# A change to a kernel

A Trainium2 kernel in Tile. Each change is traced through the code before it is run; then its result is given, and at the end why.

## The inputs

From the reference program:

~~~python
D_MODEL = 2048
BATCH = 1
SEQ = 256
DEPTH = 1
DEC_BATCH = 8
DEC_SEQ = 8
PAST_LEN = 2048
PAGE_SIZE = 128
MIX_WIDTH = D_MODEL
C_CONV = MIX_WIDTH // 2
CONV_WIDTH = 31
RWKV_HEAD_DIM = 64
RWKV_WIDTH = MIX_WIDTH - C_CONV
RWKV_HEADS = RWKV_WIDTH // RWKV_HEAD_DIM
DECAY_LORA = 96
A_LORA = 96
GATE_LORA = 256
N_RWKV_COLS = 3 * RWKV_WIDTH + DECAY_LORA + A_LORA + GATE_LORA
N_IN_COLS = 2 * C_CONV + N_RWKV_COLS
N_MEM = 256
XA_HEADS = 4
XA_HEAD_DIM = D_MODEL // XA_HEADS
D_FF = 11 * D_MODEL // 4
FFN_CONV_WIDTH = 3
RMS_EPS = 1e-6
LN_EPS = 1e-5
GN_EPS = 64e-5
kernel_name = 'hymba_conformer_rwkv7_convffn_xattn_step'
~~~

The reference program's inputs, by name, type and shape:

~~~text
x_prompt: float32 [1, 256, 2048]
x_sample: float32 [8, 8, 2048]
cache_mem_k: float32 [1, 8, 256, 4, 512]
cache_mem_v: float32 [1, 8, 256, 4, 512]
state_conv: float32 [1, 8, 30, 1024]
state_shift: float32 [1, 8, 3520]
state_wkv: float32 [1, 8, 16, 64, 64]
state_ffn: float32 [1, 8, 2, 11264]
mem_prompt: float32 [1, 256, 2048]
norm_mix_pre: float32 [1, 2048]
w_in: float32 [1, 2048, 5568]
conv_dw: float32 [1, 31, 1024]
conv_dw_b: float32 [1, 1024]
conv_ln_g: float32 [1, 1024]
conv_ln_b: float32 [1, 1024]
rwkv_mu: float32 [1, 3520]
w0: float32 [1, 1024]
w_lora: float32 [1, 96, 1024]
a0: float32 [1, 1024]
a_lora: float32 [1, 96, 1024]
g_lora: float32 [1, 256, 1024]
k_k: float32 [1, 1024]
k_a: float32 [1, 1024]
r_k: float32 [1, 1024]
ln_x_g: float32 [1, 1024]
ln_x_b: float32 [1, 1024]
w_out: float32 [1, 2048, 2048]
norm_mix_post: float32 [1, 2048]
norm_xa_pre: float32 [1, 2048]
norm_mem: float32 [1, 2048]
w_q: float32 [1, 2048, 2048]
w_k: float32 [1, 2048, 2048]
w_v: float32 [1, 2048, 2048]
w_o: float32 [1, 2048, 2048]
norm_xa_post: float32 [1, 2048]
norm_ffn_pre: float32 [1, 2048]
w_up: float32 [1, 2048, 11264]
ffn_dw: float32 [1, 3, 11264]
ffn_dw_b: float32 [1, 11264]
w_down: float32 [1, 5632, 2048]
norm_ffn_post: float32 [1, 2048]
~~~

## The kernel

This version passes the check below. Parts that the changes do not touch are left out, as marked.

~~~python
import math
from contextlib import ExitStack
import concourse.bass as bass
import concourse.tile as tile
from concourse import mybir
from concourse.masks import make_identity
from concourse._compat import with_exitstack
F32 = mybir.dt.float32
F16 = mybir.dt.float16
U8 = mybir.dt.uint8
AF = mybir.ActivationFunctionType
ALU = mybir.AluOpType
AX = mybir.AxisListType
PSUM = bass.MemoryType.PSUM
P = 128
NPR = 256
NB = 8
NT = 8
NS = NB * NT
T = NPR + NS
D = 2048
KD = D // P
# ... lines 23 to 25 left out
KF = FF // P
CW = 31
SX = 32.0
SW = 1024.0
INV = 1.0 / (SX * SW)
C1 = -0.5 * math.exp(-0.5)
RING = 1024
AHEAD = 1200
PRI = 3000
LAT = 1.2
CLAT = 20.0
# ... lines 37 to 53 stand in the diff
    id16 = cst.tile([P, P], F16, name="id16")
    V.tensor_copy(id16, ident)
    ones = cst.tile([P, P], F32, name="ones")
    V.memset(ones, 1.0)
    bones = cst.tile([P, P], F32, name="bones")
# ... lines 59 to 63 left out
    V.tensor_tensor(dsel, ident[:, 0:64], ident[:, 64:128], ALU.add)
# ... lines 65 to 68 left out
    LM = cst.tile([P, 7, 64], F16, name="LM")
    bmask = cst.tile([P, NB], F32, name="bmask")
    EM = cst.tile([P, 64], U8, name="EM")
    RM = cst.tile([P, 330], F16, name="RM")
# ... lines 73 to 76 left out
        G.affine_select(out=t, in_=t, compare_op=ALU.is_ge, fill=0.0, base=base, pattern=pattern, channel_multiplier=cm)
    vr = tc.alloc_tile_pool(name="vr", bufs=1)
    with tc.tile_pool(name="mk", bufs=1) as mk:
# ... lines 80 to 94 left out
        V.tensor_tensor(bmask, bm[:, 0], bm[:, 1], ALU.add)
# ... lines 96 to 107 left out
    vD_names = ["norm_mix_pre", "norm_mix_post", "norm_xa_pre", "norm_mem", "norm_xa_post", "norm_ffn_pre", "norm_ffn_post"]
    vR_names = ["conv_ln_g", "conv_ln_b", "conv_dw_b", "w0", "a0", "k_k", "k_a", "r_k", "ln_x_g", "ln_x_b"]
# ... lines 110 to 112 left out
    cdw = cst.tile([P, 8, CW], F32, name="cdw")
    stR = cst.tile([P, NB, 26], F32, name="stR")
    stL = cst.tile([96, NB, 2], F32, name="stL")
    def wpiece(src, k0, nk, segs):
        n = sum(c for _, c in segs) * nk
        with tc.high_priority(offset=AHEAD):
            raw = ring.tile([P, RING], F32, tag="raw", bufs=3, name="raw")
# ... lines 120 to 124 left out
            hi = ring.tile([P, RING], F16, tag="whi", bufs=3, name="whi")
# ... lines 126 to 129 left out
    def dense_steps(psum, src, KT, segs, mts, op, N, evac):
        tot = sum(c for _, c in segs)
        nk = RING // tot
        while KT % nk:
            nk -= 1
        accs = [psum.tile([P, 512], F32, tag="acc", name="acc", **({"bufs": 2} if psum is psA else {})) for _ in mts]
        for k0 in range(0, KT, nk):
            hi, lo = wpiece(src, k0, nk, segs)
            for mi, (sg, off, w) in enumerate(mts):
                base = sum(c for _, c in segs[:sg]) * nk
                for k in range(nk):
                    c = base + k * segs[sg][1] + off
                    kt = k0 + k
                    xh, xl = op(kt)
                    st = kt == 0
                    mm(accs[mi][:w, :N], hi[:, c:c + w], xh, st, False)
                    mm(accs[mi][:w, :N], hi[:, c:c + w], xl, False, False)
                    mm(accs[mi][:w, :N], lo[:, c:c + w], xh, False, kt == KT - 1)
                    yield
                if k0 + nk == KT:
                    r_ = evac(mi, accs[mi])
                    if r_ is not None:
                        yield from r_
    def dense(*a):
        for _ in dense_steps(*a):
            pass
    def opn(t):
        return lambda k: (t[:, k, 0, :], t[:, k, 1, :])
    def split(dh, dl, src, scale):
        A.activation(dh, src, AF.Copy, scale=scale)
        V.scalar_tensor_tensor(dl, src, scale, dh, ALU.mult, ALU.subtract)
    def norm_in(pool, psum, loads, gcol, op):
# ... lines 162 to 174 left out
        rs = pool.tile([P, 4], F32, tag="nrs", name="nrs")
# ... lines 176 to 192 left out
    opA = tc.alloc_tile_pool(name="opA", bufs=1, side="right")
    h1 = opA.tile([P, KD, 2, T], F16, tag="h", name="h1")
    rwmix = opA.tile([P, 8, 2, T], F16, name="rwmix")
    cvmix = opA.tile([P, 8, 2, T], F16, name="cvmix")
    cvs = opA.tile([P, 2, T], F32, name="cvs")
# ... lines 198 to 200 left out
            return psA.tile([P, 512], F32, tag="T", bufs=2, name=name)
        with tc.high_priority(offset=3 * AHEAD):
# ... lines 203 to 248 left out
    vD = {nm: vecD[:, 16 * n:16 * n + 16] for n, nm in enumerate(vD_names)}
    vR = {nm: vecR[:, 8 * n:8 * n + 8] for n, nm in enumerate(vR_names)}
# ... lines 251 to 257 left out
    ra = tc.alloc_tile_pool(name="ra", bufs=1, side="right", reuse_waits="tile")
    rb = tc.alloc_tile_pool(name="rb", bufs=2, side="right", reuse_waits="tile")
# ... lines 260 to 264 left out
    for t_ in ABs_ + AMs_ + AMss_ + BDs_:
# ... lines 266 to 269 left out
    def shift(acc, w, st, mu, shi, tag, pool=None):
# ... lines 271 to 298 left out
    def unit(nm, C):
        t_ = rb.tile([C, nm * C], F32, tag="GG" + ("p" if C == P else "s"), name="GG")
# ... lines 301 to 305 left out
        psT = psA.tile([P, 512], F32, tag="T", bufs=2, name="psT")
# ... lines 307 to 356 left out
    streams = []
    def spawn(g_):
        streams.append(Stream(g_))
        return streams[-1]
# ... lines 361 to 372 left out
    def drive(g_):
        for _ in g_:
            while step():
                pass
# ... lines 377 to 379 left out
    def until(cond):
        while not cond():
            idle()
    def join(*ss):
        while not all(s_.done for s_ in ss):
# ... lines 385 to 388 left out
    def sm(t_):
        return t_[:, 256:320].rearrange("p (b e) -> p b e", e=NT)
# ... lines 391 to 394 left out
    def prepare(i, r, k, v):
        c = slice(i, i + 1)
        lw = ra.tile([96, 2, P], F32, tag="lw", name="lw")
        with tc.high_priority(offset=AHEAD):
# ... lines 399 to 409 left out
        ps = etile("pss")
# ... lines 411 to 464 left out
        kt = rb.tile([P, T], F32, tag="kt", name="kt")
# ... lines 466 to 473 left out
        kh = ra.tile([P, 2, NS], F32, tag="kh", name="kh")
# ... lines 475 to 478 left out
        px = etile("px")
# ... lines 480 to 484 left out
        px = etile("px")
# ... lines 486 to 490 left out
        px = etile("px")
# ... lines 492 to 496 left out
    def pair(i, AR, bt, kt, bon, tvkb, ts_, pc):
# ... lines 498 to 549 left out
        _, (XR, SD) = yield from join(inv_, sst_)
# ... lines 551 to 609 left out
        def sample_part():
# ... lines 611 to 616 left out
            for q in range(2):
                G.tensor_tensor(kx[q], ts_[:, 1].unsqueeze(1).broadcast_to([P, 4, P]),
                                bmask[:, 4 * q:4 * q + 4].unsqueeze(2).broadcast_to([P, 4, P]), ALU.mult)
            yield from invert(AMS[:, 0], GGs, 2, 64, 3)
            yield from solve(64, 2, AMS[:, 1:4], GGs, ts_[0:64, 0], from_cache(0), from_cache(1))
            px = mtile("pSn")
            for q in range(2):
                for h in range(2):
                    hc = slice(64 * h, 64 * h + 64)
                    mm(px[hc, q * 256:(q + 1) * 256], ts_[:, 0, hc], kx[q][:, :, hc], True, True, True)
            for q in range(2):
                bq = slice(4 * q, 4 * q + 4)
                SN = ra.tile([P, 4, HD], F32, tag="SN", name="SN")
                V.tensor_tensor(SN, px[:, q * 256:(q + 1) * 256].rearrange("p (b j) -> p b j", j=HD), SD[:, bq], ALU.add)
                for h in range(2):
                    SP.dma_start(O[7][0][bq, 2 * i + h].rearrange("b i j -> i b j"), SN[64 * h:64 * h + 64])
        yield from join(spawn(prompt_part()), spawn(sample_part()))
        Y6 = Y.rearrange("p c (h f) -> p (c h) f", f=HD)
        st = rb.tile([P, 4, 6], F32, tag="st", name="st")
        V.tensor_reduce(st[:, 0, :], Y6, AX.X, ALU.add)
        V.tensor_scalar(st[:, 0, :], st[:, 0, :], 1.0 / HD, None, ALU.mult)
        V.tensor_tensor(Y6, Y6, st[:, 0, :].unsqueeze(2).broadcast_to([P, 6, HD]), ALU.subtract)
        y2 = ra.tile([P, 6, HD], F32, tag="y2", name="y2")
        A.activation(y2, Y6, AF.Square)
        V.tensor_reduce(st[:, 1, :], y2, AX.X, ALU.add)
        V.tensor_scalar(st[:, 2, :], st[:, 1, :], 1.0 / HD, 64e-5, ALU.mult, ALU.add)
        G.tensor_tensor(st[:, 3, :], st[:, 2, :], nhalf[:, 0:6], ALU.pow)
        V.tensor_tensor(Y6, Y6, st[:, 3, :].unsqueeze(2).broadcast_to([P, 6, HD]), ALU.mult)
        gw = ra.tile([P, 2, P], F32, tag="gw", name="gw")
        with tc.high_priority(offset=AHEAD):
            SP.dma_start(gw, I["g_lora"][0][:, i * P:(i + 1) * P].rearrange("(k p) c -> p k c", p=P))
# ... lines 648 to 653 left out
        px = mtile("pYt")
# ... lines 655 to 658 left out
        A.activation(yo, px[:, :T], AF.Identity, bias=vR["ln_x_b"][:, c], scale=vR["ln_x_g"][:, c])
        G.tensor_tensor(yo, yo, bon, ALU.add)
        G.tensor_tensor(yo, yo, g, ALU.mult)
        split(rwmix[:, i, 0, :], rwmix[:, i, 1, :], yo, SX)
    scf = I["state_conv"][0].rearrange("b j c -> (b j) c")
    pasts, tailed = [0], [0]
    def past(sc, GB):
        gs = GB[:, 286:590].rearrange("p (b e) -> p b e", e=38)
        yield 5.0
        px = mtile("pcs")
        for z in range(2):
            turn(px[:, z * 120:(z + 1) * 120], sc[:, z, :], ident[:120, :120])
        A.activation(gs[:, :, 0:30], px[:, 0:240].rearrange("p (b e) -> p b e", e=30), AF.Copy)
        pasts[0] += 1
    def tails(c, GB, gs):
        tl = ra.tile([P, NS], F32, tag="ctl", name="ctl")
        G.tensor_copy(tl.rearrange("p (b e) -> p b e", e=NT), gs[:, :, 30:38])
        yield CLAT
        px = mtile("pco")
        turn(px[0:30, 0:P], GB[:, 256:286], ident)
        turn(px[0:64, P:2 * P], tl, ident)
        co = ra.tile([64, 2, P], F32, tag="co", name="co")
        A.activation(co[0:30, 0, :], px[0:30, 0:P], AF.Copy)
        A.activation(co[:, 1, :], px[0:64, P:2 * P], AF.Copy)
        SP.dma_start(O[2][0, 0][:, c * P:(c + 1) * P], co[0:30, 0, :])
# ... lines 684 to 689 stand in the diff
            gate[mi] = acc
            if mi == 0:
                return
            th = ra.tile([P, T], F32, tag="cth", name="cth")
            A.activation(th, acc[:, :T], AF.Tanh, scale=0.5 * INV)
            ga = ra.tile([P, T], F32, tag="cga", name="cga")
            A.activation(ga, gate[0][:, :T], AF.Copy, scale=0.5 * INV)
            gs = GB[:, 286:590].rearrange("p (b e) -> p b e", e=38)
            until(lambda: pasts[0] > c)
# ... lines 699 to 713 stand in the diff
        for i in range(8):
            while (i // 2, i % 2) not in xs3 or i - hdone[0] > 2:
                yield 0.3
            x_ = xs3[i // 2, i % 2]
            got[i] = yield from prepare(i, x_["r"], x_["k"], x_["v"])
            edone[0] += 1
    def second_stage(par):
        for i in range(par, 8, 2):
            while i not in got:
                yield 0.3
            yield 1.0
            yield from pair(i, *got[i])
            hdone[0] += 1
    def columns(q):
        part = {0: {}, 1: {}}
        def ev(kind, t0):
            def f_(mi, acc):
                t_ = t0 + 2 * q + mi
                until(lambda: edone[0] >= 2 * q + mi - 1)
                part[mi][kind] = shift(acc, P, stR[:, :, t_], vRmu[:, t_:t_ + 1], t_, f"{kind}x")
                if len(part[mi]) == 3:
                    xs3[q, mi] = part[mi]
            return f_
        for kind, t0 in (("k", 8), ("r", 0), ("v", 16)):
# ... lines 738 to 744 stand in the diff
        with tc.high_priority(offset=AHEAD):
            SP.dma_start(sc, scf[:, c * P:(c + 1) * P].rearrange("(a r) c -> r a c", r=120))
        spawn(past(sc, GB))
        yield from dense_steps(psA, w_in, KD, [(c * P, P), (W + c * P, P)], [(0, 0, P), (1, 0, P)], opn(h1), T, conv_evac(c, GB))
    mst = cst.tile([P, 2, 8], F32, name="mst")
    def memo_steps():
        for j in range(2):
            for q in range(4):
                xm = ring.tile([P, RING], F32, tag="raw", bufs=3, name="xm")[:, 0:512]
                SP.dma_start(xm, I["mem_prompt"][0, j * P:(j + 1) * P, q * 512:(q + 1) * 512])
                jk = ring.tile([P, RING], F16, tag="whi", bufs=3, name="xj")[:, 0:512]
                A.activation(jk, xm, AF.Square, accum_out=mst[:, j, q:q + 1])
                px = psA.tile([P, 512], F32, tag="acc", bufs=2, name="pm")
                for z in range(4):
                    turn(px[:, z * P:(z + 1) * P], xm[:, z * P:(z + 1) * P], ident)
                clock[0] += 0.9
                yield
                for z in range(4):
                    f, cols = 4 * q + z, slice(j * P, (j + 1) * P)
# ... lines 764 to 766 left out
            V.tensor_reduce(mst[:, j, 4:5], mst[:, j, 0:4], AX.X, ALU.add)
            V.tensor_scalar(mst[:, j, 5:6], mst[:, j, 4:5], 1.0 / D, 1e-6, ALU.mult, ALU.add)
            G.tensor_tensor(mst[:, j, 6:7], mst[:, j, 5:6], nhalf[:, 0:1], ALU.pow)
            V.tensor_scalar(mst[:, j, 7:8], mst[:, j, 6:7], INV, None, ALU.mult)
    def mem_steps(src, dst):
        for n in range(4):
            accs = [psA.tile([P, 512], F32, tag="acc", name="acck", bufs=2) for _ in range(2)]
            for k0 in range(0, KD, 2):
                hi, lo = wpiece(src, k0, 2, [(n * 512, 512)])
                for j in range(2):
                    for k in range(2):
                        kt, c, cols = k0 + k, slice(k * 512, (k + 1) * 512), slice(j * P, (j + 1) * P)
                        mm(accs[j], memo[:, kt, 0, cols], hi[:, c], kt == 0, False)
                        mm(accs[j], memo[:, kt, 1, cols], hi[:, c], False, False)
                        mm(accs[j], memo[:, kt, 0, cols], lo[:, c], False, kt == KD - 1)
                        yield
            for j in range(2):
                kv = kvst[:, j]
                A.activation(kv, accs[j], AF.Copy, scale=mst[:, j, 7:8])
                SP.dma_start(dst[0, 0, j * P:(j + 1) * P, n, :], kv)
    def rstd_steps(psum, pool, ssum, n, eps, scale, tag):
        px = psum.tile([P, 512], F32, tag="x" if psum is psA else "m", name="prs", **({"bufs": 1} if psum is psA else {}))
        cols = (slice(0, 128), slice(128, 256), slice(192, 320))
        for j, cl in enumerate(cols):
            mm(px[:, 8 * j:8 * j + 1], ssum[:, cl], ones[:, 0:1], True, True)
        st = (cst if psum is psA else pool).tile([P, 2, 3], F32, tag="rst", bufs=1 if psum is psA else 2, name="rst")
        V.tensor_scalar(st[:, 0], px[:, 0:24:8], 1.0 / n, eps, ALU.mult, ALU.add)
        G.tensor_tensor(st[:, 1], st[:, 0], nhalf[:, 0:3], ALU.pow)
        if psum is psA:
            dg = ra.tile([P, 590], F32, tag="GB", bufs=2, name="rdg")[:, 0:3 * P].rearrange("p (j c) -> p j c", c=P)
        else:
            dg = pool.tile([P, 3, P], F32, tag="rdg", bufs=1, name="rdg")
        if scale != 1.0:
            V.tensor_scalar(st[:, 1], st[:, 1], scale, None, ALU.mult)
        V.tensor_tensor(dg, ident.unsqueeze(1).broadcast_to([P, 3, P]), st[:, 1].unsqueeze(2).broadcast_to([P, 3, P]), ALU.mult)
        yield 3.0
        px = psum.tile([P, 512], F32, tag="x" if psum is psA else "m", name="prb", **({"bufs": 1} if psum is psA else {}))
        mm(px[:, 0:128], ones, dg[:, 0], True, True)
        mm(px[:, 128:256], ones, dg[:, 1], True, True)
        mm(px[:, 256:320], ones, dg[:, 2, 64:128], True, True)
        if tag is None:
            return px[:, :T]
        rb_ = pool.tile([P, T], F32, tag=tag, bufs=1, name=tag)
        V.tensor_copy(rb_, px[:, :T])
        return rb_
    def rstd_all(*a):
        g_ = rstd_steps(*a)
        while True:
            try:
                next(g_)
            except StopIteration as e_:
                return e_.value
    def norm_conv():
        px = etile("pmu")
        mm(px[:, :T], ones, cvs[:, 0], True, True)
        mu = ra.tile([P, T], F32, tag="cth", name="mu")
        A.activation(mu, px[:, :T], AF.Copy, scale=1.0 / W)
        for c in range(8):
            cv = cvmix[:, c].rearrange("p y t -> p (y t)").bitcast(F32)
            V.tensor_tensor(cv, cv, mu, ALU.subtract)
            sq = ra.tile([P, 330], F32, tag="e", bufs=5, name="csq")[:, :T]
            A.activation(sq, cv, AF.Square)
            if c == 0:
                G.tensor_copy(cvs[:, 1], sq)
            else:
                G.tensor_tensor(cvs[:, 1], cvs[:, 1], sq, ALU.add)
        yield 12.0
        rl = yield from rstd_steps(psA, ra, cvs[:, 1], W, 1e-5, 1.0, "cga")
        hb = cst.tile([P, 2, 8], F32, name="hb")
        V.tensor_scalar(hb[:, 0], vR["conv_ln_g"], 0.5, None, ALU.mult)
        V.tensor_scalar(hb[:, 1], vR["conv_ln_b"], 0.5, None, ALU.mult)
        for c in range(8):
            cv = cvmix[:, c].rearrange("p y t -> p (y t)").bitcast(F32)
            y = ra.tile([P, 330], F32, tag="e", bufs=5, name="cy")[:, :T]
            V.tensor_tensor(y, cv, rl, ALU.mult)
            th = ra.tile([P, 330], F32, tag="e", bufs=5, name="cth2")[:, :T]
            A.activation(th, y, AF.Tanh, bias=hb[:, 1, c:c + 1], scale=hb[:, 0, c:c + 1])
            V.tensor_scalar(y, y, vR["conv_ln_g"][:, c:c + 1], vR["conv_ln_b"][:, c:c + 1], ALU.mult, ALU.add)
            V.scalar_tensor_tensor(y, th, 1.0, y, ALU.add, ALU.mult)
            split(cvmix[:, c, 0, :], cvmix[:, c, 1, :], y, 0.5 * SX)
    def new_shift():
        SP.dma_start(O[3][0][:, 0:CW - 1 - NT, :], I["state_conv"][0][:, NT:CW - 1, :])
        for n in range(3):
# ... lines 850 to 853 left out
            for q in range(3):
                b = 3 * n + q - 1
                dst = O[4][0, 0] if b < 0 else O[5][0, b]
                SP.dma_start(dst[0:3072].rearrange("(t p) -> t p", p=P), sh[24 * q:24 * q + 24, :])
            yield
        px = etile("pSh")
# ... lines 860 to 862 left out
        sh = ra.tile([P, 590], F32, tag="GB", bufs=2, name="shl")[0:9, 0:448]
        V.tensor_copy(sh, px[0:9, 0:448])
        SP.dma_start(O[4][0, :, 3072:3520], sh[0:1, :])
        SP.dma_start(O[5][0, :, 3072:3520], sh[1:9, :])
    def weights():
        for q in range(4):
            yield from columns(q)
            yield from conv_dense(2 * q)
            yield from conv_dense(2 * q + 1)
# ... lines 872 to 877 stand in the diff
    with tc.manual_schedule(engines={mybir.EngineType.PE}):
        for a_ in (first_stage(), second_stage(0), second_stage(1)):
            spawn(a_)
        drive(weights())
        hm_ = opA.tile([P, KD * 2 * T], F16, tag="h", name="memo")
        memo = hm_[:, 0:KD * 2 * NPR].rearrange("p (k y t) -> p k y t", y=2, t=NPR)
        kvst = hm_[:, KD * 2 * NPR:].bitcast(F32).rearrange("p (j c) -> p j c", c=512)
        drive(memory())
# ... lines 886 to 891 stand in the diff
    bw = tc.alloc_tile_pool(name="bw", bufs=2, reuse_waits="tile")
    xr = opB.tile([P, KD, T], F32, bufs=1, name="xr")
    def load_residual(xl):
        xp, xs_ = I["x_prompt"][0], I["x_sample"].rearrange("b t d -> (b t) d")
        for q in range(4):
            tl = []
            for j, (src, rows) in enumerate(((xp[0:128], 128), (xp[128:256], 128), (xs_, 64))):
                xt = xl.tile([P, 512], F32, tag=f"xt{j}", bufs=2, name="xt")
                SP.dma_start(xt[:rows], src[:, q * 512:(q + 1) * 512])
                tl.append((xt, rows))
            for z in range(4):
                px = psB.tile([P, 512], F32, tag="m", name="pxr")
# ... lines 904 to 908 left out
    def keep_in(mt):
        return lambda f, mi, acc: V.tensor_scalar(mt[:, f, :], acc[:, :T], INV, None, ALU.mult)
    def project(src, KT, op, store, ssum):
        def evac(f0):
            def f_(mi, acc):
                f = f0 + mi
                sq = bw.tile([P, T], F32, tag="bsq", name="bsq")
                A.activation(sq, acc[:, :T], AF.Square, scale=INV)
                store(f, mi, acc)
                if f == 0:
                    G.tensor_copy(ssum, sq)
                else:
                    (V if f > 11 else G).tensor_tensor(ssum, ssum, sq, ALU.add)
# ... lines 922 to 929 stand in the diff
            V.tensor_tensor(z, mt[:, f, :], rs, ALU.mult)
            V.scalar_tensor_tensor(xr[:, f, :], z, g_post[:, c], xr[:, f, :], ALU.mult, ALU.add)
            A.activation(hop[:, f, 0, :], xr[:, f, :], AF.Copy, scale=g_pre[:, c])
            V.scalar_tensor_tensor(hop[:, f, 1, :], xr[:, f, :], g_pre[:, c], hop[:, f, 0, :], ALU.mult, ALU.subtract)
            sq = bw.tile([P, T], F32, tag="bsq", name="bsq2")
            A.activation(sq, xr[:, f, :], AF.Square)
            if f == 0:
# ... lines 937 to 943 stand in the diff
    sums = opB.tile([P, 5, T], F32, bufs=1, name="sums")
    mt1 = opB.tile([P, KD, T], F32, tag="op", name="mt1")
    def mixop(kt):
        t_, c = (cvmix, kt) if kt < 8 else (rwmix, kt - 8)
        return t_[:, c, 0, :], t_[:, c, 1, :]
    qz = tc.alloc_tile_pool(name="qz", bufs=1, reuse_waits="tile")
    qs = qz.tile([P, KD, 2, 2, 160], F16, name="qs")
    atw = [qz.tile([P, 2, 2, 4, 160], F16, name=f"ats{g}") for g in range(2)]
    for t_ in [qs[:, 2 * f:2 * f + 2] for f in range(KD // 2)] + [t_[:, z] for t_ in atw for z in range(2)]:
        G.memset(t_, 0.0)
    with tc.tile_pool(name="xl", bufs=1, side="right", reuse_waits="tile") as xl:
        load_residual(xl)
    project(I["w_out"][0], KD, mixop, keep_in(mt1), sums[:, 0])
# ... lines 957 to 969 stand in the diff
                v_ = qf[:, 256 + 32 * g:288 + 32 * g].rearrange("p (b e) -> p b e", e=8)
                dh = qs[:, f, 0, g, :].rearrange("p (b e) -> p b e", e=40)[:, :, 0:8]
# ... lines 972 to 979 stand in the diff
    KC, VC = I["cache_mem_k"][0], I["cache_mem_v"][0]
    def load_kv(src, h):
        with tc.high_priority(offset=AHEAD):
# ... lines 983 to 989 stand in the diff
        for z in range(2):
            px = psB.tile([P, 512], F32, tag="m", name="pk")
            for d in range(2):
                for m in range(2):
                    dc = m * 512 + (2 * z + d) * P
                    turn(px[:, d * 256 + m * P:d * 256 + (m + 1) * P], raw[:, dc:dc + P], ident)
# ... lines 996 to 1009 stand in the diff
        V.tensor_scalar(s[:, 1, 0:n], s[:, 0, 0:n], -SCL, None, ALU.mult)
        e = at.tile([P, 2, NPR], F32, tag="e", bufs=2, name="e")
        for j in range(n):
            A.activation(e[:, j], pv[:, j], AF.Exp, bias=s[:, 1, j:j + 1], scale=SCL, accum_out=s[:, 2, j:j + 1])
        V.reciprocal(s[:, 3, 0:n], s[:, 2, 0:n])
# ... lines 1015 to 1028 stand in the diff
                o_ = px[:, tt * 256:(tt + 1) * 256]
# ... lines 1030 to 1037 stand in the diff
                turn(px[:, m * 256 + tt * P:m * 256 + (tt + 1) * P], e[:, tt, m * P:(m + 1) * P], ident)
        ah = at.tile([P, 512], F16, tag="ah", bufs=2, name="ah")
# ... lines 1040 to 1048 stand in the diff
                    dc = slice(m * 512 + (2 * z + d) * P, m * 512 + (2 * z + d + 1) * P)
                    mc = slice(m * 256, (m + 1) * 256)
                    mm(o_, vh[:, dc], ah[:, mc], m == 0, False)
                    mm(o_, vl[:, dc], ah[:, mc], False, False)
                    mm(o_, vh[:, dc], al[:, mc], False, m == 1)
# ... lines 1054 to 1067 stand in the diff
            turn(px[:, m * P:(m + 1) * P], e[:, 0, m * P:(m + 1) * P], ident)
        for m in range(2):
            pv = px[:, m * P:(m + 1) * P].rearrange("p (h b e) -> p h b e", h=4, b=4)
            dh = ats[:, 0, m].rearrange("p h (b e) -> p h b e", e=40)[:, :, :, 0:8]
# ... lines 1072 to 1137 stand in the diff
    qz.release()
    fp = tc.alloc_tile_pool(name="fp", bufs=1, side="right", reuse_waits="tile")
    act = fp.tile([P, KF, 2, T], F16, name="act")
    fq = tc.alloc_tile_pool(name="fq", bufs=1, side="right", reuse_waits="tile")
    fdw = fq.tile([P, 4, 2 * KF], F32, name="fdw")
    stF = fq.tile([P, NB, 2, 2 * KF], F32, name="stF")
    nF = fq.tile([P, 9, 2, 2 * KF], F32, name="nF")
    for j in range(4):
        ld = fq.tile([88, P], F32, tag="fld", bufs=2, name="fld")
        src = I["ffn_dw"][0, j] if j < 3 else I["ffn_dw_b"][0]
        SP.dma_start(ld, src.rearrange("(t p) -> t p", p=P))
        px = psB.tile([P, 512], F32, tag="m", name="pfd")
# ... lines 1150 to 1152 left out
    sff = I["state_ffn"][0].rearrange("b j (t p) -> (b j t) p", p=P)
    for a in range(11):
        ld = fq.tile([P, P], F32, tag="fls", bufs=2, name="fls")
        SP.dma_start(ld, sff[a * P:(a + 1) * P, :])
        px = psB.tile([P, 512], F32, tag="m", name="pfs")
# ... lines 1158 to 1164 stand in the diff
            U = fq.tile([P, 338], F32, tag="U" + tg, bufs=2, name="U")
            us = U[:, 258:338].rearrange("p (b e) -> p b e", e=10)
            G.memset(U[:, 0:2], 0.0)
            G.tensor_copy(us[:, :, 0:2], stF[:, :, :, j])
            V.tensor_tensor(U[:, 2:258], acc[:, 0:256], rf[:, 0:256], ALU.mult)
            V.tensor_tensor(us[:, :, 2:10], sm(acc), sm(rf), ALU.mult)
# ... lines 1171 to 1174 left out
            for t_ in (1, 2):
                V.scalar_tensor_tensor(c, U[:, t_:t_ + 336], fdw[:, t_, j:j + 1], c, ALU.mult, ALU.add)
            return c
        def f_(mi, acc):
            accs[mi] = acc
# ... lines 1180 to 1183 left out
            cv = one(j + KF, accs[mi], "v")
            th = fq.tile([P, 336], F32, tag="fth", bufs=2, name="fth")
            A.activation(th, cu, AF.Tanh, scale=0.5)
            V.scalar_tensor_tensor(cu, th, 1.0, cu, ALU.add, ALU.mult)
            V.tensor_tensor(cu, cu, cv, ALU.mult)
            split(act[:, j, 0, 0:256], act[:, j, 1, 0:256], cu[:, 0:256], 0.5 * SX)
            cs = cu[:, 256:336].rearrange("p (b e) -> p b e", e=10)[:, :, 2:10]
            split(sm(act[:, j, 0]), sm(act[:, j, 1]), cs, 0.5 * SX)
        return f_
    for j0 in range(0, KF, 2):
        dense(psB, I["w_up"][0], KD, [(j0 * P, 256), (FF + j0 * P, 256)],
              [(0, 0, P), (0, P, P), (1, 0, P), (1, P, P)], opn(h3), T, ffn_evac(j0))
    nFf = nF.rearrange("p n j t -> p (n j) t")
    for z in range(18):
        px = psB.tile([P, 512], F32, tag="m", name="pnf")
# ... lines 1199 to 1201 left out
        dst = O[8][0, 0] if z < 2 else O[9][0, (z - 2) // 2]
        SP.dma_start(dst[z % 2].rearrange("(t p) -> t p", p=P), fo)
# ... lines 1204 to 1206 left out
    x01 = opB.tile([P, 2, D], F32, tag="op", name="x01")
    x2 = yo.tile([64, D], F32, name="x2")
    m01 = opB.tile([P, 2, D], F32, tag="op", name="m01")
    m2 = yo.tile([64, D], F32, name="m2")
    xtok, mtok = (x01[:, 0], x01[:, 1], x2), (m01[:, 0], m01[:, 1], m2)
    for q in range(4):
        for j in range(3):
            px = psB.tile([P, 512], F32, tag="m", name="pxt")
# ... lines 1215 to 1217 left out
    gpost = vD["norm_ffn_post"]
    pt_ = {}
    def turned(f, mi, acc):
        z = bw.tile([P, T], F32, tag="qf", name="mtf")
        V.tensor_scalar(z, acc[:, :T], gpost[:, f:f + 1], INV, ALU.mult, ALU.mult)
        for j in range(3):
            if mi == 0:
                pt_[j] = psB.tile([P, 512], F32, tag="m", name="pmt")
            turn(pt_[j][:rows[j], mi * P:(mi + 1) * P], z[:, j * P:j * P + rows[j]], ident)
            if mi == 3 and f < KD - 1:
                A.activation(mtok[j][:, (f - 3) * P:(f + 1) * P], pt_[j][:rows[j]], AF.Copy)
    project(I["w_down"][0], KF, opn(act), turned, sums[:, 4])
    px = psB.tile([P, 512], F32, tag="m", name="pfs")
    for j in range(3):
        mm(px[:rows[j], 8 * j:8 * j + 1], sums[:, 4, j * P:j * P + rows[j]], ones[:, 0:1], True, True)
    st = yo.tile([P, 2, 3], F32, name="yst")
    for pj, cj in ((P, slice(0, 2)), (64, slice(2, 3))):
        V.tensor_scalar(st[:pj, 0, cj], px[:pj, 0:24:8][:, cj], 1.0 / D, 1e-6, ALU.mult, ALU.add)
        G.tensor_tensor(st[:pj, 1, cj], st[:pj, 0, cj], nhalf[:pj, cj], ALU.pow)
    yp, ys = O[0][0], O[1].rearrange("b t d -> (b t) d")
    dst = (yp[0:128], yp[128:256], ys)
    for n in (3, 0, 1, 2):
        for j in range(3):
            nc_ = slice(n * 512, (n + 1) * 512)
            o_ = xtok[j][:, nc_]
            V.scalar_tensor_tensor(o_, pt_[j][:rows[j]] if n == 3 else mtok[j][:, nc_], st[:rows[j], 1, j:j + 1], o_, ALU.mult, ALU.add)
            SP.dma_start(dst[j][:, nc_], o_)
    yo.release()
    fp.release()
    bw.release()
    opB.release()
    psB.release()
_INS = ['x_prompt', 'x_sample', 'cache_mem_k', 'cache_mem_v', 'state_conv', 'state_shift', 'state_wkv', 'state_ffn',
        'mem_prompt', 'norm_mix_pre', 'w_in', 'conv_dw', 'conv_dw_b', 'conv_ln_g', 'conv_ln_b', 'rwkv_mu', 'w0',
        'w_lora', 'a0', 'a_lora', 'g_lora', 'k_k', 'k_a', 'r_k', 'ln_x_g', 'ln_x_b', 'w_out', 'norm_mix_post',
        'norm_xa_pre', 'norm_mem', 'w_q', 'w_k', 'w_v', 'w_o', 'norm_xa_post', 'norm_ffn_pre', 'w_up', 'ffn_dw',
# ... lines 1254 to 1257 left out
def kernel(**inputs):
    import numpy as _np
    import concourse.bacc as _bacc
    from concourse.bass_utils import run_bass_kernel_spmd as _run
    nc = _bacc.Bacc("TRN2", target_bir_lowering=False, num_devices=1)
    arrays, ins, outs = {}, {}, []
    for name in _INS:
        a = _np.ascontiguousarray(inputs[name])
        arrays[f"in_{name}_dram"] = a
# ... lines 1267 to 1273 stand in the diff
~~~

## The check

Each version is built for the chip and then run in the instruction-level simulator with its race detector on. The run must end, and the outputs must be finite and agree with the reference within bounds. A version can fail by a data race, a semaphore race, a deadlock, NaN or inf, wrong values, a read of memory that it has not written, or a refusal by the build. The simulator fills memory that was never written with NaN and refuses most reads of bytes that still belong to an earlier tile. Tile gives a tile its slot at its first write; tiles of one tag take their slots in the order in which the code first writes them, while other ready work may be reordered; a deadlock over slots is found when the kernel is built.

## Change 1, to the kernel above

~~~diff
--- before.py
+++ after.py
@@ -37,17 +37,17 @@
 KVB = 9
 KVR = 5
 @with_exitstack
-def hybrid_step_kernel(ctx: ExitStack, tc: tile.TileContext, I, O):
+def hybrid_step_kernel(ctx: ExitStack, tc: tile.TileContext, I, O, stop=None, dbg=None):
     nc = tc.nc
     V, A, G, TE, SP = nc.vector, nc.scalar, nc.gpsimd, nc.tensor, nc.sync
     cst = ctx.enter_context(tc.tile_pool(name="cst", bufs=1))
     ring = ctx.enter_context(tc.tile_pool(name="ring", bufs=1))
-    clock = [0.0]
-    def mm(out, lhsT, rhs, start, stop, skip=False):
-        TE.matmul(out, lhsT=lhsT, rhs=rhs, start=start, stop=stop, skip_group_check=skip)
-        clock[0] += math.prod(rhs.shape[1:]) * (4 if rhs.dtype == F32 else 1) / 2400.0
+    clock, pe = [0.0], [None]
+    def mm(out, lhsT, rhs, start, stop, skip=False, share=1):
+        pe[0] = TE.matmul(out, lhsT=lhsT, rhs=rhs, start=start, stop=stop, skip_group_check=skip)
+        clock[0] += math.prod(rhs.shape[1:]) * (4 if rhs.dtype == F32 else 1) / (2400.0 * share)
     def turn(out, in_, idn):
-        TE.transpose(out, in_, idn)
+        pe[0] = TE.transpose(out, in_, idn)
         clock[0] += in_.shape[0] / 1200.0
     ident = cst.tile([P, P], F32, name="ident")
     make_identity(nc, ident)
@@ -684,6 +684,28 @@
         for b in range(NB):
             SP.dma_start(O[3][0, b, CW - 1 - NT:CW - 1, c * P:(c + 1) * P], co[8 * b:8 * b + 8, 1, :])
         tailed[0] += 1
+    def late(ins):
+        tc.add_manual_dep(ins.ins, pe[0].ins.name, mybir.DependencyInfo(mybir.DependencyClass.NoSync, mybir.DependencyReason.DATA), reason="late")
+    def taps(c, GB, gs):
+        cv = cvmix[:, c].rearrange("p y t -> p (y t)").bitcast(F32)
+        n = 0
+        while cnext[0] < c:
+            yield 0.3
+        for j in range(CW):
+            for o_, i_ in ((cv[:, 0:256], lambda j: GB[:, j:j + 256]), (sm(cv), lambda j: gs[:, :, j:j + 8])):
+                if j == 0:
+                    late(V.tensor_scalar(o_, i_(0), cdw[:, c, 0:1], vR["conv_dw_b"][:, c:c + 1], ALU.mult, ALU.add))
+                else:
+                    late(V.scalar_tensor_tensor(o_, i_(j), cdw[:, c, j:j + 1], o_, ALU.mult, ALU.add))
+                n += 1
+                if n % 2 == 0:
+                    yield 0.6
+        cnext[0] += 1
+        if c == 0:
+            G.tensor_copy(cvs[:, 0], cv)
+        else:
+            G.tensor_tensor(cvs[:, 0], cvs[:, 0], cv, ALU.add)
+    cnext = [0]
     def conv_evac(c, GB):
         gate = {}
         def f_(mi, acc):
@@ -699,15 +721,7 @@
             V.scalar_tensor_tensor(GB[:, 30:286], th[:, 0:256], 1.0, ga[:, 0:256], ALU.add, ALU.mult)
             V.scalar_tensor_tensor(gs[:, :, 30:38], sm(th), 1.0, sm(ga), ALU.add, ALU.mult)
             spawn(tails(c, GB, gs))
-            cv = cvmix[:, c].rearrange("p y t -> p (y t)").bitcast(F32)
-            for o_, i_ in ((cv[:, 0:256], lambda j: GB[:, j:j + 256]), (sm(cv), lambda j: gs[:, :, j:j + 8])):
-                V.tensor_scalar(o_, i_(0), cdw[:, c, 0:1], vR["conv_dw_b"][:, c:c + 1], ALU.mult, ALU.add)
-                for j in range(1, CW):
-                    V.scalar_tensor_tensor(o_, i_(j), cdw[:, c, j:j + 1], o_, ALU.mult, ALU.add)
-            if c == 0:
-                G.tensor_copy(cvs[:, 0], cv)
-            else:
-                G.tensor_tensor(cvs[:, 0], cvs[:, 0], cv, ALU.add)
+            spawn(taps(c, GB, gs))
         return f_
     got, edone, hdone, xs3 = {}, [0], [0], {}
     def first_stage():
@@ -738,7 +752,7 @@
             c0 = W * 2 + t0 * P + q * 256
             yield from dense_steps(psA, w_in, KD, [(c0, 256)], [(0, 0, 128), (0, 128, 128)], opn(h1), T, ev(kind, t0))
     def conv_dense(c):
-        until(lambda: tailed[0] >= c - 1)
+        until(lambda: tailed[0] >= c - 1 and cnext[0] >= c - 1)
         GB = ra.tile([P, 590], F32, tag="GB", bufs=2, name="GB")
         G.memset(GB[:, 0:30], 0.0)
         sc = ra.tile([120, 2, P], F32, tag="sc", name="sc")
@@ -872,6 +886,7 @@
     def memory():
         yield from memo_steps()
         yield from mem_steps(I["w_k"][0], O[10])
+        until(lambda: cnext[0] == 8)
         spawn(norm_conv())
         spawn(new_shift())
         yield from mem_steps(I["w_v"][0], O[11])
@@ -886,6 +901,9 @@
         until(lambda: not streams)
     rb.release()
     ra.release()
+    if dbg is not None:
+        SP.dma_start(dbg["rwmix"], rwmix)
+        SP.dma_start(dbg["cvmix"], cvmix)
     psA.release()
     psB = tc.alloc_tile_pool(name="psB", bufs=4, space=PSUM)
     opB = tc.alloc_tile_pool(name="opB", bufs=2, reuse_waits="tile")
@@ -922,8 +940,9 @@
             return f_
         for n in range(4):
             dense(psB, src, KT, [(n * 512, 512)], [(0, z * P, P) for z in range(4)], op, T, evac(4 * n))
-    def residual(mt, ssum, g_post, g_pre, hop, ssum2):
-        rs = rstd_all(psB, bw, ssum, D, 1e-6, 1.0, None)
+    def residual(mt, ssum, g_post, g_pre, hop, ssum2, out):
+        yield 3.6
+        rs = yield from rstd_steps(psB, bw, ssum, D, 1e-6, 1.0, None)
         for f in range(KD):
             c = slice(f, f + 1)
             z = bw.tile([P, T], F32, tag="qf", name="rz")
@@ -937,7 +956,11 @@
                 G.tensor_copy(ssum2, sq)
             else:
                 G.tensor_tensor(ssum2, ssum2, sq, ALU.add)
-        return rstd_all(psB, bw, ssum2, D, 1e-6, INV, "rs2")
+        yield 2.3
+        out.append(None)
+        yield 21.0
+        out[0] = yield from rstd_steps(psB, bw, ssum2, D, 1e-6, INV, "rs2")
+        out.append(None)
     gpre = cst.tile([P, 2, KD], F32, name="gpre")
     V.tensor_scalar(gpre[:, 0], vD["norm_xa_pre"], SX, None, ALU.mult)
     V.tensor_scalar(gpre[:, 1], vD["norm_ffn_pre"], SX, None, ALU.mult)
@@ -957,13 +980,13 @@
     opA.release()
     at = tc.alloc_tile_pool(name="at", bufs=1, side="right", reuse_waits="tile")
     h2 = opB.tile([P, KD, 2, T], F16, tag="op", name="h2")
-    rq = residual(mt1, sums[:, 0], vD["norm_mix_post"], gpre[:, 0], h2, sums[:, 1])
-    qp = opB.tile([P, KD, 2, NPR], F16, tag="op", name="qp")
+    qdone, rqs = [0], []
     def q_evac(f0):
         def f_(mi, acc):
             f = f0 + mi
+            until(lambda: len(rqs) > 1)
             qf = bw.tile([P, T], F32, tag="qf", name="qf")
-            V.tensor_tensor(qf, acc[:, :T], rq, ALU.mult)
+            V.tensor_tensor(qf, acc[:, :T], rqs[0], ALU.mult)
             split(qp[:, f, 0, :], qp[:, f, 1, :], qf[:, 0:256], SX)
             A.activation(qf[:, 256:320], qf[:, 256:320], AF.Copy, scale=SX)
             for g in range(2):
@@ -972,8 +995,8 @@
                 dl = qs[:, f, 1, g, :].rearrange("p (b e) -> p b e", e=40)[:, :, 0:8]
                 G.tensor_copy(dh, v_)
                 G.tensor_tensor(dl, v_, dh, ALU.subtract)
+            qdone[0] += 1
         return f_
-    oop = opB.tile([P, KD, 2, T], F16, tag="op", name="oop")
     SCL = 1.0 / (SX * SX * math.sqrt(512.0))
     SA = 4096.0
     KO, VO = O[10][0, 0], O[11][0, 0]
@@ -983,7 +1006,15 @@
             raw = at.tile([P, RING], F32, tag="kvr", bufs=KVR, name="rawkv")
             SP.dma_start(raw.rearrange("p (m d) -> p m d", d=512), src[:, h, :].rearrange("(m p) d -> p m d", p=P))
         return raw
+    slots = []
+    def room(n):
+        while any(not t_[0] for t_ in slots[max(len(slots) - KVB, 0):max(len(slots) - KVB + n, 0)]):
+            yield 0.3
+    def take():
+        slots.append([False])
+        return slots[-1]
     def keys(src, h):
+        t_ = take()
         raw = load_kv(src, h)
         kh = at.tile([P, 4, NPR], F16, tag="kh", bufs=KVB, name="kh")
         kl = at.tile([P, 4, NPR], F16, tag="kl", bufs=KVB, name="kl")
@@ -996,14 +1027,16 @@
             pv = px.rearrange("p (d m) -> p d m", m=NPR)
             A.activation(kh[:, 2 * z:2 * z + 2], pv, AF.Copy, scale=SX)
             V.scalar_tensor_tensor(kl[:, 2 * z:2 * z + 2], pv, SX, kh[:, 2 * z:2 * z + 2], ALU.mult, ALU.subtract)
-        return kh, kl
+            yield 0.6
+        return kh, kl, t_
     def values(src, h):
+        t_ = take()
         raw = load_kv(src, h)
         vh = at.tile([P, RING], F16, tag="kh", bufs=KVB, name="vh")
         vl = at.tile([P, RING], F16, tag="kl", bufs=KVB, name="vl")
         A.activation(vh, raw, AF.Copy, scale=SX)
         V.scalar_tensor_tensor(vl, raw, SX, vh, ALU.mult, ALU.subtract)
-        return vh, vl
+        return vh, vl, t_
     def softmax(pv, n):
         s = at.tile([P, 4, 2], F32, tag="sst", bufs=2, name="sst")
         V.tensor_reduce(s[:, 0, 0:n], pv, AX.X, ALU.max)
@@ -1015,14 +1048,14 @@
         for j in range(n):
             V.tensor_scalar(e[:, j], e[:, j], s[:, 3, j:j + 1], SA, ALU.mult, ALU.mult)
         return e
-    kvp, k0 = {}, []
-    for n in range(4):
-        dense(psB, I["w_q"][0], KD, [(n * 512, 512)], [(0, z * P, P) for z in range(4)], opn(h2), T, q_evac(4 * n))
-        k0 += [keys(KC[n // 2], h) for h in (2 * (n % 2), 2 * (n % 2) + 1)]
-    def prompt_scores(h):
-        kvp[h] = keys(KO, h), values(VO, h)
-        kh, kl = kvp[h][0]
-        px = psB.tile([P, 512], F32, tag="acc", name="psc")
+    def acc_bank(name):
+        return psB.tile([P, 512], F32, tag="acc", name=name)
+    def prompt_attention(h):
+        yield from room(2)
+        vh, vl, tv_ = values(VO, h)
+        kh, kl, tk_ = yield from keys(KO, h)
+        yield 1.0
+        px = acc_bank("psc")
         for tt in range(2):
             tc_ = slice(tt * P, (tt + 1) * P)
             for d in range(4):
@@ -1030,8 +1063,9 @@
                 mm(o_, qp[:, 4 * h + d, 0, tc_], kh[:, d], d == 0, False)
                 mm(o_, qp[:, 4 * h + d, 1, tc_], kh[:, d], False, False)
                 mm(o_, qp[:, 4 * h + d, 0, tc_], kl[:, d], False, d == 3)
-        return softmax(px.rearrange("p (t m) -> p t m", m=NPR), 2)
-    def prompt_values(h, e):
+        tk_[0] = True
+        e = softmax(px.rearrange("p (t m) -> p t m", m=NPR), 2)
+        yield 4.5
         px = psB.tile([P, 512], F32, tag="m", name="pat")
         for m in range(2):
             for tt in range(2):
@@ -1040,9 +1074,9 @@
         al = at.tile([P, 512], F16, tag="al", bufs=2, name="al")
         A.activation(ah, px, AF.Copy)
         V.tensor_tensor(al, px, ah, ALU.subtract)
-        vh, vl = kvp[h][1]
+        yield 1.8
         for z in range(2):
-            px = psB.tile([P, 512], F32, tag="acc", name="pav")
+            px = acc_bank("pav")
             for d in range(2):
                 o_ = px[:, d * 256:(d + 1) * 256]
                 for m in range(2):
@@ -1054,14 +1088,18 @@
             for d in range(2):
                 f = 4 * h + 2 * z + d
                 split(oop[:, f, 0, 0:256], oop[:, f, 1, 0:256], px[:, d * 256:(d + 1) * 256], 1.0 / SA)
-    def sample_scores(g, b, pss, kt=None):
-        kt = kt or [keys(KC[4 * g + b], h) for h in range(4)]
+            yield 0.6
+        tv_[0] = True
+    TILES = [(hh, g) for hh in range(2) for g in range(2)]
+    def sample_scores(hp, b, pss, kt):
         bc = slice(32 * b, 32 * b + 32)
         for d in range(4):
             for z in range(3):
-                for h in range(4):
-                    mm(pss[32 * h:32 * h + 32, 0:256], qs[:, 4 * h + d, 1 if z == 1 else 0, g, bc],
-                       kt[h][1 if z == 2 else 0][:, d], b == 0 and d == 0 and z == 0, b == 3 and d == 3 and z == 2)
+                for j, (hh, g) in enumerate(TILES):
+                    mm(pss[32 * j:32 * j + 32, 0:256], qs[:, 4 * (2 * hp + hh) + d, 1 if z == 1 else 0, g, bc],
+                       kt[j][1 if z == 2 else 0][:, d], b == 0 and d == 0 and z == 0, b == 3 and d == 3 and z == 2, share=4)
+        for t_ in kt:
+            t_[2][0] = True
     def sample_weights(e, ats):
         px = psB.tile([P, 512], F32, tag="m", name="pas")
         for m in range(2):
@@ -1072,66 +1110,88 @@
             dl = ats[:, 1, m].rearrange("p h (b e) -> p h b e", e=40)[:, :, :, 0:8]
             A.activation(dh, pv, AF.Copy)
             V.tensor_tensor(dl, pv, dh, ALU.subtract)
-        return ats
-    def sample_values(g, b, ats, pos):
-        vt = [values(VC[4 * g + b], h) for h in range(4)]
+    def sample_values(b, ats, pos, vt):
         bc = slice(32 * b, 32 * b + 32)
         for m in range(2):
             for z in range(3):
-                for h in range(4):
-                    mm(pos[32 * h:32 * h + 32, :], ats[:, 1 if z == 1 else 0, m, h, bc],
-                       vt[h][1 if z == 2 else 0][:, m * 512:(m + 1) * 512],
-                       b == 0 and m == 0 and z == 0, b == 3 and m == 1 and z == 2)
-    def sample_out(g, pos):
+                for j in range(4):
+                    mm(pos[32 * j:32 * j + 32, :], ats[:, 1 if z == 1 else 0, m, j, bc],
+                       vt[j][1 if z == 2 else 0][:, m * 512:(m + 1) * 512],
+                       b == 0 and m == 0 and z == 0, b == 3 and m == 1 and z == 2, share=4)
+        for t_ in vt:
+            t_[2][0] = True
+    def sample_out(hp, pos):
         os_ = at.tile([P, 512], F32, tag="os", bufs=2, name="os_")
         A.activation(os_, pos, AF.Copy, scale=1.0 / SA)
+        yield 1.2
         px = psB.tile([P, 512], F32, tag="m", name="pot")
         for d in range(4):
             turn(px[:, d * P:(d + 1) * P], os_[:, d * P:(d + 1) * P], ident)
         for d in range(4):
-            pv = px[:, d * P:(d + 1) * P].rearrange("p (h t) -> p h t", h=4)
-            oc = slice(256 + 32 * g, 288 + 32 * g)
-            dh, dl = oop[:, d::4, 0, oc], oop[:, d::4, 1, oc]
+            pv = px[:, d * P:(d + 1) * P].rearrange("p (h t) -> p h t", h=2)
+            f = slice(8 * hp + d, 8 * hp + d + 5, 4)
+            dh, dl = oop[:, f, 0, 256:320], oop[:, f, 1, 256:320]
             A.activation(dh, pv, AF.Copy)
             V.tensor_tensor(dl, pv, dh, ALU.subtract)
-    def acc_bank(name):
-        return psB.tile([P, 512], F32, tag="acc", name=name)
-    pss = [None, None]
-    pos, ats, ep = [None, None], [None, None], {}
-    pss[0] = acc_bank("pss")
-    sample_scores(0, 0, pss[0], k0[0:4])
-    sample_scores(0, 1, pss[0], k0[4:8])
-    ep[0] = prompt_scores(0)
-    sample_scores(0, 2, pss[0])
-    sample_scores(0, 3, pss[0])
-    e0 = softmax(pss[0][:, 0:256].unsqueeze(1), 1)
-    prompt_values(0, ep[0])
-    ep[1] = prompt_scores(1)
-    ats[0] = sample_weights(e0, atw[0])
-    pos[0] = acc_bank("pos")
-    sample_values(0, 0, ats[0], pos[0])
-    prompt_values(1, ep[1])
-    sample_values(0, 1, ats[0], pos[0])
-    pss[1] = acc_bank("pss")
-    sample_scores(1, 0, pss[1])
-    sample_values(0, 2, ats[0], pos[0])
-    sample_scores(1, 1, pss[1])
-    sample_values(0, 3, ats[0], pos[0])
-    sample_out(0, pos[0])
-    sample_scores(1, 2, pss[1])
-    ep[2] = prompt_scores(2)
-    sample_scores(1, 3, pss[1])
-    e1 = softmax(pss[1][:, 0:256].unsqueeze(1), 1)
-    prompt_values(2, ep[2])
-    ep[3] = prompt_scores(3)
-    ats[1] = sample_weights(e1, atw[1])
-    pos[1] = acc_bank("pos")
-    sample_values(1, 0, ats[1], pos[1])
-    sample_values(1, 1, ats[1], pos[1])
-    prompt_values(3, ep[3])
-    sample_values(1, 2, ats[1], pos[1])
-    sample_values(1, 3, ats[1], pos[1])
-    sample_out(1, pos[1])
+    late_ = [False]
+    def sample_attention():
+        kt = {}
+        def ktiles(hp, b):
+            kt[hp, b] = []
+            for hh, g in TILES:
+                yield from room(1)
+                kt[hp, b].append((yield from keys(KC[4 * g + b], 2 * hp + hh)))
+        def vtiles(hp, b):
+            v_ = []
+            for hh, g in TILES:
+                yield from room(1)
+                v_.append(values(VC[4 * g + b], 2 * hp + hh))
+            return v_
+        yield from ktiles(0, 0)
+        yield from ktiles(0, 1)
+        for hp in range(2):
+            while qdone[0] < 8 * hp + 8:
+                yield 0.5
+            late_[0] = hp == 1
+            yield 1.5
+            pss = acc_bank("pss")
+            for b in range(4):
+                if b > 1:
+                    yield from ktiles(hp, b)
+                    yield 1.5
+                sample_scores(hp, b, pss, kt[hp, b])
+            e = softmax(pss[:, 0:256].unsqueeze(1), 1)
+            yield 3.0
+            sample_weights(e, atw[hp])
+            vt = yield from vtiles(hp, 0)
+            yield 2.0
+            pos = acc_bank("pos")
+            for b in range(4):
+                sample_values(b, atw[hp], pos, vt)
+                if b < 3:
+                    vt = yield from vtiles(hp, b + 1)
+                    yield 0.8
+                if hp == 0 and b > 1:
+                    yield from ktiles(1, b - 2)
+            yield from sample_out(hp, pos)
+    def prompts():
+        for h in range(4):
+            while not late_[0]:
+                yield 0.5
+            yield from prompt_attention(h)
+    mt2 = []
+    with tc.manual_schedule(engines={mybir.EngineType.PE}):
+        sa_ = spawn(sample_attention())
+        pa_ = spawn(prompts())
+        rq_ = spawn(residual(mt1, sums[:, 0], vD["norm_mix_post"], gpre[:, 0], h2, sums[:, 1], rqs))
+        until(lambda: len(rqs) > 0)
+        qp = opB.tile([P, KD, 2, NPR], F16, tag="op", name="qp")
+        oop = opB.tile([P, KD, 2, T], F16, tag="op", name="oop")
+        for n in range(2):
+            drive(dense_steps(psB, I["w_q"][0], KD, [(n * 512, 512)], [(0, z * P, P) for z in range(4)], opn(h2), T, q_evac(4 * n)))
+        for n in range(4, 8):
+            drive(dense_steps(psB, I["w_q"][0], KD, [(n * 256, 256)], [(0, z * P, P) for z in range(2)], opn(h2), T, q_evac(2 * n)))
+        until(lambda: not streams)
     mt2 = opB.tile([P, KD, T], F32, tag="op", name="mt2")
     project(I["w_o"][0], KD, opn(oop), keep_in(mt2), sums[:, 2])
     at.release()
@@ -1158,7 +1218,10 @@
         turn(px[:, 0:P], ld, ident)
         A.activation(stFf[:, a * P:(a + 1) * P], px[:, 0:P], AF.Copy)
     h3 = opB.tile([P, KD, 2, T], F16, tag="op", name="h3")
-    rf = residual(mt2, sums[:, 2], vD["norm_xa_post"], gpre[:, 1], h3, sums[:, 3])
+    rfs = []
+    for _ in residual(mt2, sums[:, 2], vD["norm_xa_post"], gpre[:, 1], h3, sums[:, 3], rfs):
+        pass
+    rf = rfs[0]
     def ffn_evac(j0):
         accs = {}
         def one(j, acc, tg):
@@ -1267,7 +1330,7 @@
         ins[name] = nc.dram_tensor(f"in_{name}_dram", a.shape, mybir.dt.from_np(a.dtype), kind="ExternalInput").ap()
     for i, shape in enumerate(_OUTS):
         outs.append(nc.dram_tensor(f"out_{i}_dram", shape, F32, kind="ExternalOutput").ap())
-    with tile.TileContext(nc, schedule_with_timeline_sim=True) as tc:
+    with tile.TileContext(nc) as tc:
         hybrid_step_kernel(tc, ins, outs)
     r = _run(nc, [arrays], core_ids=[0])
     return tuple(r.results[0][f"out_{i}_dram"] for i in range(len(_OUTS)))
~~~

### Trace

1. Hunks in order.
- Signature gains `stop`, `dbg`; `mm` and `turn` record `pe[0]`; `share` alters only `clock`.
- New `late` (NoSync edge to the last PE instruction) and `taps`: the conv taps become a stream; touches `GB` (tag GB, bufs 2), `cvmix`, `cvs`, `cnext`.
- `conv_evac` spawns `taps`; `conv_dense` and `memory` wait on `cnext`.
- `dbg` DMAs, dead with `dbg=None`.
- `residual` becomes a generator, result in `out`; `rs` stays in PSUM tag "m".
- `qp`, `oop` allocation moves; `q_evac` waits on `rqs`, counts `qdone`.
- `slots`/`room`/`take` track tags kh, kl (KVB=9); `keys` yields.
- Attention is rewritten as streams; sample tiles regrouped as (hh, g); psB tags "acc" and "m", 4 banks each.
- A second `manual_schedule` on PE; w_q split into 2×512 and 4×256.
- FFN residual drained by a loop; `schedule_with_timeline_sim` dropped.

2. Conv taps. Can GB be rewritten under `taps`? `conv_dense(c)` takes the slot of GB(c-2) after `cnext[0] >= c - 1`; `cnext[0] += 1` follows tap 30 of c-2. `cvs[:, 0]` is copied at c=0, added for 1..7, ordered by `while cnext[0] < c`; no yield lies between the increment and the add. `until(lambda: cnext[0] == 8)` precedes `norm_conv`, and `rdg` and `shl` reuse GB only after it. `late` points at a PE instruction already traced, so the edge runs backwards. Closed.

3. Names and shapes. `qp` is read in `q_evac`, first run after its allocation. `oop` is first written in `sample_out(0)`, after `qdone >= 8`. `rqs[0]` is set before the second `out.append(None)`, which `len(rqs) > 1` demands. For n=4..7, `q_evac(2 * n)` gives f=8..15 at columns 1024..2047; nk = 1024//256 = 4 divides 16. `slice(8 * hp + d, 8 * hp + d + 5, 4)` at hp=1, d=3 gives f=11, 15, stop 16. Columns of `pv` are j·32+t with j=(hh,g), so each hh holds 64 tokens g·32+8b+e, matching `256:320`. Indices agree.

4. opB tag "op", bufs 2: mt1, h2, qp, oop. `qp` needs mt1's slot, read last in `residual`, traced before. `oop` needs h2's slot, read by every w_q matmul up to n=7. So the first write of `oop` cannot run until the last w_q matmul.

5. Where is that first write traced? `sample_out(0)` follows `sample_values` b=0..3 of hp=0. Clock for w_q: each `mm` is 320/2400 = 0.133; n=4..7 holds 4·2·16·3 = 384 matmuls, 51 units. The sample stream from `qdone == 8`: yield 1.5; b=2,3 each 4 keys × 1.2 + 1.5 = 6.3, total 12.6; 3.0; 2.0; three 0.8; `ktiles(1,0)`, `ktiles(1,1)` 4.8 each; 1.2: about 32 units of yields. Its own PE work also advances the clock, during which the dense does not progress: scores 4×48×256/9600 = 5.1, values 4×24×512/9600 = 5.1, turns 8×0.107 per key. Only the yielded time, about 32 units, goes to the dense, against 51 needed. The Stream class (in lines 307 to 356) is left out, so the unit of a yield is taken from its use beside `clock`. On that reading `sample_out(0)` is traced while w_q stands near n=6.

6. What then blocks? `A.activation(dh, pv, AF.Copy)` into `oop` waits for h2's release, that is for w_q matmuls traced later. Only PE is under `manual_schedule`; other ready work on ACT and DVE may be reordered past it. Those later matmuls need `wpiece` (tags raw, whi, wlo, independent of `oop`) and "acc" slots. The PSUM tile `pot` (tag "m") stays held until the `oop` writes run. After `sample_out(0)` the stream idles at `while qdone[0] < 16`, and `prompts` idles on `late_[0]`, so no further "m" tile is written before w_q ends: `ktiles(1,0)` and `ktiles(1,1)` came earlier. `pot` blocks nothing on PE. This closes, since remaining dense work takes no "m" tile.

7. Tag "acc", 4 slots, during n=4..7. Each dense takes 2; `pss` or `pos` takes 1; `pos` follows `pss` after its softmax. If allocation rotates, the question is first-write order. Example: accs(4)a,b, pss, accs(5)a,b. Five tiles, but accs(4) are evacuated by `q_evac`, traced before accs(5), so at most accs(n) plus pss plus pos are live: 4. Slots come from a free pool at first write. `pss` is allocated after `yield 1.5`, when accs of n=1 (4 tiles) are all evacuated, as `qdone` reached 8. For n=0,1 all four banks serve the dense, and the sample stream takes none then. In hp=1: pss or pos (at most both briefly) plus one `psc` or `pav`, two `pav` at most. Worst count pss, pos, pav, pav = 4, and pss is already released by softmax. Fits.

8. Tag "m" while `rs` is live through 16 trips of f. No yield lies inside that loop, so readers are traced at once. `prs` is read before `yield 3.0`. `keys` reads its `px` before `yield 0.6`. Every "m" tile has its readers traced before a yield, bar step 6. The Trainium skill, PSUM — Partial Sum Buffer, warns of two groups in one bank and quadrant; `pss[32*j:32*j+32]` uses one quadrant per j, as before.

9. kh/kl slots. `ktiles(0,0)`, `(0,1)` take 8 of 9. At b=2, `room(1)` checks `slots[-9]`-equivalent entries: len 8 gives [0:0], len 9 gives [0:1], freed by `sample_scores` b=0. In values b=2: slots hold vt(3) 4 unfreed, then `ktiles(1,0)` 4 more: 8; the checked entries are older, freed. At b=3, vt freed, `ktiles(1,1)`: 8 live.

10. hp=1 with prompts: could `room` stall both streams? Entries: 32 from hp=0 (K0..15, V16..31), kt(1,0) = 32..35, kt(1,1) = 36..39; len 40. `room(2)` checks [31:33], includes 32, waits until scores b=0; both b=0, b=1 run without a yield. Then the sample takes one, the prompt takes two; the prompt's V is freed only at its end. The sample stalls once 9 later takes reach that V, while the prompt progresses without further room, so it frees. The prompt waits on sample entries only while holding nothing; the sample's group of 4 is then not blocked by a prompt entry. No trace-time stall. Is first-write order equal to take order? `values` and `keys` write up to the first yield right after `take`; the prompt's two takes have no yield between. Live tiles never exceed 9.

11. kvr (5 slots): `raw` in `keys` lives across one yield; two streams hold at most 2. Tag "e", bufs 2: sample e held 3.0, prompt e held 4.5, one each; a new e by either stream follows its own readers. "qf" and "bsq" in `residual` and `q_evac` do not span yields. KO, VO were stored in the earlier phase under the same names.

12. Engine neighbours: `G.tensor_copy(dh, v_)` unchanged and SBUF only; no new operand type. Space: pool `at` gains no tag; growth is nil.

13. Weighing. No certain fault is found. The riskiest access is the `oop` write in `sample_out(0)`, waiting on h2's slot; it is closed by `while qdone[0] < 8 * hp + 8`, which keeps new "m" tiles off PE until w_q is traced, provided ACT and DVE are reordered past it. A slot deadlock at build is the remaining possibility. The forecast is a pass.

Verdict before the run: it passes the check (chance of passing: 62 in 100).

### Result

The version passed the check.

## Why change 1 passed

A near version deadlocked:

~~~text
DeadlockException: Deadlock detected!
Tile kh_12201 (needed by I-12208, InstActivation from kernel.py::1020) is waiting for a slot of tag 'kh' (without tag= or offset=, a tile's tag is its name) of pool 'at' (bufs=9); all of that tag's slots are held by kh_11925, kh_11955, kh_11991, kh_12021, kh_12165, vh_12135, vh_12141, vh_12147, vh_12153.
Tile pk_12289 (needed by I-12290, InstMatmult from kernel.py::50) is waiting for a slot of tag 'm' of pool 'psB' (bufs=4); all of that tag's slots are held by pk_12203, pk_12216, pk_12242, pk_12255.
[cut]
~~~

From that version to this one (the hunks that bear on the fault; 6 others are left out):

~~~diff
--- before.py
+++ after.py
@@ -1007,5 +1007,13 @@
             SP.dma_start(raw.rearrange("p (m d) -> p m d", d=512), src[:, h, :].rearrange("(m p) d -> p m d", p=P))
         return raw
+    slots = []
+    def room(n):
+        while any(not t_[0] for t_ in slots[max(len(slots) - KVB, 0):max(len(slots) - KVB + n, 0)]):
+            yield 0.3
+    def take():
+        slots.append([False])
+        return slots[-1]
     def keys(src, h):
+        t_ = take()
         raw = load_kv(src, h)
         kh = at.tile([P, 4, NPR], F16, tag="kh", bufs=KVB, name="kh")
@@ -1043,6 +1052,7 @@
         return psB.tile([P, 512], F32, tag="acc", name=name)
     def prompt_attention(h):
-        kh, kl = yield from keys(KO, h)
-        vh, vl = values(VO, h)
+        yield from room(2)
+        vh, vl, tv_ = values(VO, h)
+        kh, kl, tk_ = yield from keys(KO, h)
         yield 1.0
         px = acc_bank("psc")
@@ -1105,4 +1119,6 @@
                        vt[j][1 if z == 2 else 0][:, m * 512:(m + 1) * 512],
                        b == 0 and m == 0 and z == 0, b == 3 and m == 1 and z == 2, share=4)
+        for t_ in vt:
+            t_[2][0] = True
     def sample_out(hp, pos):
         os_ = at.tile([P, 512], F32, tag="os", bufs=2, name="os_")
@@ -1124,7 +1140,12 @@
             kt[hp, b] = []
             for hh, g in TILES:
+                yield from room(1)
                 kt[hp, b].append((yield from keys(KC[4 * g + b], 2 * hp + hh)))
         def vtiles(hp, b):
-            return [values(VC[4 * g + b], 2 * hp + hh) for hh, g in TILES]
+            v_ = []
+            for hh, g in TILES:
+                yield from room(1)
+                v_.append(values(VC[4 * g + b], 2 * hp + hh))
+            return v_
         yield from ktiles(0, 0)
         yield from ktiles(0, 1)
@@ -1151,8 +1170,8 @@
                 sample_values(b, atw[hp], pos, vt)
                 if b < 3:
-                    vt = vtiles(hp, b + 1)
+                    vt = yield from vtiles(hp, b + 1)
                     yield 0.8
-                if hp == 0 and b in (0, 2):
-                    yield from ktiles(1, b // 2)
+                if hp == 0 and b > 1:
+                    yield from ktiles(1, b - 2)
             yield from sample_out(hp, pos)
     def prompts():
~~~

The tightest place is tag "kh", 9 slots, shared by `kh` and `vh`. The deciding rule comes from the code: under `manual_schedule` PE keeps trace order, so a tile cannot wait for a slot that only a later-traced matmul frees when that wait holds up PE work traced before the matmul.

The near version had `if hp == 0 and b in (0, 2)` with `ktiles(1, b // 2)`. At b=2 it held 4 `kh` from `ktiles(1, 0)` and 4 `vh` from `vtiles(0, 3)`, then asked for 4 more: 12 against 9. The message lists five `kh` and four `vh`, so kh_12165 is likely the first key of `ktiles(1, 1)` and kh_12201 the second. The four `pk` tiles holding tag 'm' are likely those of the second and third keys, which cannot be evacuated. I-12290 then stalls PE ahead of `sample_values` b=3, which would release the `vh`.

This version has `if hp == 0 and b > 1` with `ktiles(1, b - 2)`. At b=2 it holds 4 `vh` and 4 `kh`. At b=3 the readers of the `vh` are traced before `ktiles(1, 1)`, so 8 are live.

`room(1)` and `room(2)` hold a take back until the entry nine takes earlier has its readers traced, which also bounds the prompt stream. Removing `room` alone: not run.

On a chip. No chip run of this version is shown, and a pass in the simulator leaves that open.

The trace in hindsight. Step 9 decided it: 8 live tiles at b=2 and at b=3, against 9 slots. Step 10's entries 32..39 and window [31:33] recount correctly. Step 13 named the `oop` write as the riskiest access, whereas the near run failed on tag 'kh'. Step 5's 32 against 51 recounts, but it rested on the left-out Stream class, as it said. Step 6 rested on the left-out lines of `wpiece` and on ACT and DVE work being reordered past the `oop` write. The pass settles that no slot deadlock arises over `oop`, "acc" or "m" in this build. It does not show where `sample_out(0)` falls within w_q.

To carry over. When a prefetch into a shared tag is moved inside a PE `manual_schedule`, count the live tiles of that tag at each allocation, trip by trip, against `bufs`. Check that the matmul which frees the needed slot is traced before the PE work that fills the new tile.
